# A change to a kernel

A Trainium2 kernel in Tile. Each change is traced through the code before it is run; then its result is given, and at the end why.

## The inputs

From the reference program:

~~~python
D_MODEL = 1024
BATCH = 1
SEQ = 256
DEPTH = 1
HEAD_DIM = 64
RWKV_HEADS = 8
RWKV_WIDTH = RWKV_HEADS * HEAD_DIM
MOBA_HEADS = 8
MOBA_WIDTH = MOBA_HEADS * HEAD_DIM
DECAY_LORA = 64
AAA_LORA = 64
GATE_LORA = 160
MOBA_BLOCK = 256
MOBA_TOPK = 3
Q_CHUNK = 64
ROT_DIM = HEAD_DIM // 4
ROPE_THETA = 500000.0
D_FF = 2816
CONV_WIDTH = 3
NORM_EPS = 1e-6
GN_EPS = 64e-5
N_BRANCH = 2
RWKV_IN = 3 * RWKV_WIDTH + DECAY_LORA + AAA_LORA + GATE_LORA
MOBA_IN = 3 * MOBA_WIDTH
GATE_IN = N_BRANCH * D_MODEL
IN_COLS = RWKV_IN + MOBA_IN + GATE_IN
kernel_name = 'hybrid_rwkv7_moba_convffn_block'
_drawn_inputs = setup_inputs
def setup_inputs(seed: int = 0) -> dict:
    key = jax.random.key(seed)
    ks = iter(jax.random.split(key, 32))
    L = DEPTH
    f32 = jnp.float32
    def nrm(shape, scale):
        return jax.random.normal(next(ks), shape, f32) * scale
    def unif(shape, lo, hi):
        return jax.random.uniform(next(ks), shape, f32, lo, hi)
    x = nrm((BATCH, SEQ, D_MODEL), 1.0)
    positions = jnp.broadcast_to(jnp.arange(SEQ, dtype=jnp.int32), (BATCH, SEQ))
    return {
        'x': x,
        'positions': positions,
        'norm1_g': 1.0 + nrm((L, D_MODEL), 0.02),
        'w_in': nrm((L, D_MODEL, IN_COLS), D_MODEL ** -0.5),
        'rwkv_mu': unif((L, RWKV_IN), 0.0, 1.0),
        'w_decay_up': nrm((L, DECAY_LORA, RWKV_WIDTH), 0.5 * DECAY_LORA ** -0.5),
        'decay_bias': unif((L, RWKV_WIDTH), -6.5, -1.5),
        'w_aaa_up': nrm((L, AAA_LORA, RWKV_WIDTH), 0.5 * AAA_LORA ** -0.5),
        'aaa_bias': nrm((L, RWKV_WIDTH), 0.1),
        'w_gate_up': nrm((L, GATE_LORA, RWKV_WIDTH), GATE_LORA ** -0.5),
        'rwkv_k_k': 0.85 + nrm((L, RWKV_WIDTH), 0.05),
        'rwkv_k_a': 1.0 + nrm((L, RWKV_WIDTH), 0.05),
        'rwkv_r_k': nrm((L, RWKV_HEADS, HEAD_DIM), 0.1),
        'rwkv_ln_g': 1.0 + nrm((L, RWKV_WIDTH), 0.02),
        'rwkv_ln_b': nrm((L, RWKV_WIDTH), 0.02),
        'q_norm_g': 1.0 + nrm((L, HEAD_DIM), 0.02),
        'k_norm_g': 1.0 + nrm((L, HEAD_DIM), 0.02),
        'w_branch_a': nrm((L, RWKV_WIDTH, D_MODEL), RWKV_WIDTH ** -0.5),
        'w_branch_b': nrm((L, MOBA_WIDTH, D_MODEL), MOBA_WIDTH ** -0.5),
        'w_out': nrm((L, D_MODEL, D_MODEL), D_MODEL ** -0.5),
        'norm2_g': 1.0 + nrm((L, D_MODEL), 0.02),
        'w_ffn_up': nrm((L, D_MODEL, 2 * D_FF), D_MODEL ** -0.5),
        'ffn_conv_w': nrm((L, CONV_WIDTH, D_FF), CONV_WIDTH ** -0.5),
        'ffn_conv_b': nrm((L, D_FF), 0.02),
        'w_ffn_down': nrm((L, D_FF, D_MODEL), D_FF ** -0.5),
    }
def setup_inputs(seed=0):
    import zlib
    import numpy as np
    out = dict(_drawn_inputs(seed))
    spreads = {}
    factors = {'norm1_g': 3.945,
     'w_decay_up': 8.0,
     'aaa_bias': 4.131,
     'rwkv_k_k': 30.566,
     'rwkv_k_a': 2.938,
     'rwkv_ln_g': 60.685,
     'rwkv_ln_b': 57.073,
     'q_norm_g': 29.251,
     'k_norm_g': 28.695,
     'norm2_g': 11.317,
     'ffn_conv_b': 16.134}
    for name, (base, spread) in spreads.items():
        noise = np.random.default_rng([zlib.crc32(name.encode()), seed]).standard_normal(out[name].shape)
        drawn = base * np.exp(spread * noise) if base else spread * noise
        out[name] = jnp.asarray(drawn.astype(out[name].dtype))
    for name, factor in factors.items():
        out[name] = (out[name] * factor).astype(out[name].dtype)
    return out
~~~

## The kernel

This version passes the check below. Parts that the changes do not touch are left out, as marked.

~~~python
import math
from contextlib import ExitStack
import numpy as np
import concourse.bass as bass
import concourse.tile as tile
from concourse import mybir
F32 = mybir.dt.float32
F32R = mybir.dt.float32r
I32 = mybir.dt.int32
AF = mybir.ActivationFunctionType
OP = mybir.AluOpType
AX = mybir.AxisListType
PSUM = bass.MemoryType.PSUM
DRAM = bass.MemoryType.DRAM
S = 256
D = 1024
H = 8
N = 64
CW = 512
DFF = 2816
RWKV_IN = 1824
MOBA0 = RWKV_IN
GATE0 = RWKV_IN + 3 * CW
ROT = 16
HALF = 8
NORM_EPS = 1e-6
GN_EPS = 64e-5
SLACK = {"chain": 1.7, "att": 1.4, "lv1": 2.5, "gn": 2.0}
DEC = math.exp(-0.5)
NEG = -3.0e38
def body(tc, x, positions, norm1_g, w_in, rwkv_mu, w_decay_up, decay_bias, w_aaa_up,
         aaa_bias, w_gate_up, k_k, k_a, r_k, ln_g, ln_b, q_norm_g, k_norm_g, w_branch_a,
         w_branch_b, w_out, norm2_g, w_up, conv_w, conv_b, w_down, out):
    nc = tc.nc
    act, dve, pool, pe = nc.scalar, nc.vector, nc.gpsimd, nc.tensor
    ctx = ExitStack()
    with ctx:
        cst = ctx.enter_context(tc.tile_pool(name="cst", bufs=1))
        wp = ctx.enter_context(tc.tile_pool(name="wp", bufs=1))
        sb = ctx.enter_context(tc.tile_pool(name="sb", bufs=1))
        ps = ctx.enter_context(tc.tile_pool(name="ps", bufs=1, space=PSUM))
        dr = ctx.enter_context(tc.tile_pool(name="dr", bufs=1, space=DRAM))
        joined = [False]
        NB4, NRAW, NHI, NLO = 10, 4, 4, 3
        def b8(name, shape):
            return sb.tile(shape, F32, name=name, tag="b8", bufs=5)
        def b4(name, shape=(128, 4, 256), dt=F32):
            return sb.tile(list(shape), dt, name=name, tag="b4", bufs=NB4)
        def by(name, shape=(128, 4, 256), dt=F32):
            return cst.tile(list(shape), dt, name=name, tag="by", bufs=4)
        def t1(name, shape=(128, 256), dt=F32):
            return sb.tile(list(shape), dt, name=name, tag="c1", bufs=8)
        def b2(name, shape, dt=F32):
            return sb.tile(shape, dt, name=name, tag="b2", bufs=9)
        def acc(name="acc"):
            return ps.tile([128, 512], F32, name=name, tag="acc", bufs=3)
        def chp(name="ch"):
            return ps.tile([128, 512], F32, name=name, tag="ch", bufs=3)
        def atp(name="at"):
            return ps.tile([128, 512], F32, name=name, tag="at", bufs=2)
        xr = x.rearrange("b s d -> (b s) d")
        def load_x():
            xs = []
            for t in range(2):
                xt = b4("x").rearrange("p a b -> p (a b)")
                for cs in (slice(0, 512), slice(512, 1024)):
                    nc.sync.dma_start(xt[:, cs], xr[t * 128:(t + 1) * 128, cs])
                xs.append(xt)
            return xs
        def rows(ap, n):
            return ap.rearrange("o d -> (o d)").rearrange("(n c) -> n c", c=128)
        p0 = t1("p0", (8, 128))
        p1 = t1("p1", (51, 128))
        p2 = t1("p2", (88, 128))
        mu1 = rwkv_mu[0]
        rk1 = r_k[0].rearrange("h n -> (h n)").rearrange("(n c) -> n c", c=128)
        x_sb = load_x()
        AR = b8("AR", [128, 16, 2, 64])
        ones = cst.tile([128, 512], mybir.dt.bfloat16, name="ones")
        idle = acc("idle")
        def keep_warm(n):
            for _ in range(n):
                pe.matmul(idle, ones[:, 0:128], ones, start=True, stop=True)
        jp = t1("jp", (128, 128), I32)
        jl = t1("jl", (128, 2, 64), I32)
        ident = cst.tile([128, 128], F32, name="ident")
        eps1 = cst.tile([128, 2], F32, name="eps1")
        warm = cst.tile([128, 1], F32, name="warm")
        gmask = cst.tile([128, 128], F32, name="gmask")
        bones = cst.tile([128, 128], F32, name="bones")
        rowf = cst.tile([128, 1], F32, name="rowf")
        cmask = cst.tile([128, 128], F32, name="cmask")
        rst = cst.tile([128, 4 * S], mybir.dt.bfloat16, name="rst")
        def late_consts():
            pool.memset(rst, 1.0)
            pool.memset(rst.rearrange("p (c i) -> p c i", i=64)[:, :, 0:1], 0.0)
            pool.memset(wgu[0:96, 1], 0.0)
            pool.memset(bones, 0.0)
            for q in range(2):
                pool.memset(bones[64 * q:64 * q + 64, 64 * q:64 * q + 64], 1.0)
            pool.tensor_scalar(gmask[:, 0:64], jl[:, 0], 0.0, None, op0=OP.is_gt)
            pool.tensor_scalar(gmask[:, 64:128], jl[:, 1], 0.0, None, op0=OP.is_ge)
            pool.tensor_scalar(cmask, jp, 0.0, NEG, op0=OP.is_gt, op1=OP.mult)
        def masks():
            dve.tensor_reduce(rowf, ident.rearrange("p (a b c) -> p a b c", a=4, b=2)[:, :, 1, :],
                              axis=AX.XY, op=OP.add)
        par = cst.tile([128, 59], F32, name="par")
        cpar = cst.tile([128, 88], F32, name="cpar")
        G1, MU, DB, AB, KK_, KA, RK, LG, LB, G2 = 0, 8, 23, 27, 31, 35, 39, 43, 47, 51
        omm = cst.tile([128, 15], F32, name="omm")
        omka = cst.tile([128, 4], F32, name="omka")
        def late_params():
            pt = atp("pt")
            pe.transpose(pt[:, 0:51], p1, ident[:51, :51])
            pe.transpose(pt[:, 64:152], p2, ident[:88, :88])
            dve.tensor_copy(par[:, 8:59], pt[:, 0:51])
            dve.tensor_copy(cpar, pt[:, 64:152])
            dve.tensor_scalar(omm, par[:, MU:MU + 15], -1.0, 1.0, op0=OP.mult, op1=OP.add)
            dve.tensor_scalar(omka, par[:, KA:KA + 4], -1.0, 1.0, op0=OP.mult, op1=OP.add)
        def col(i):
            return par[:, i:i + 1]
        wdu = cst.tile([128, CW], F32, name="wdu")
        wgu = cst.tile([128, 2, CW], F32, name="wgu")
        gqk = cst.tile([128, 2, 64], F32, name="gqk")
        posi = sb.tile([128, 2], I32, name="posi")
        loads, at_ = [], 0
        for r, n in ((mu1[0:1792].rearrange("(n c) -> n c", c=128), 14),
                     (mu1[1696:1824].rearrange("(n c) -> n c", c=128), 1),
                     (rows(decay_bias, 4), 4), (rows(aaa_bias, 4), 4), (rows(k_k, 4), 4), (rows(k_a, 4), 4),
                     (rk1, 4), (rows(ln_g, 4), 4), (rows(ln_b, 4), 4), (rows(norm2_g, 8), 8)):
            loads.append((p1[at_:at_ + n], r))
            at_ += n
        loads += [(p2[0:66], conv_w[0].rearrange("w (n c) -> (w n) c", c=128)), (p2[66:88], rows(conv_b, 22)),
                  (wdu[0:64], w_decay_up[0]), (wdu[64:128], w_aaa_up[0]),
                  (wgu[:, 0], w_gate_up[0, 0:128]), (wgu[96:128, 1], w_gate_up[0, 128:160])]
        for i, g in enumerate((q_norm_g, k_norm_g)):
            loads.append((gqk[:, i], bass.AP(tensor=g.tensor, offset=g.offset, ap=[[0, 128], [1, 64]])))
        loads.append((posi, positions[0].rearrange("(t p) -> p t", p=128)))
        def small_loads(n):
            for _ in range(n):
                nc.gpsimd.dma_start(*loads.pop(0))
        last_exp, last_tanh = [], []
        trig = cst.tile([128, 2, 2, HALF], F32, name="trig")
        def rope_tables():
            ang = sb.tile([128, 2, 2, HALF], F32, name="ang")
            posf = sb.tile([128, 2], F32, name="posf")
            dve.tensor_copy(posf, posi)
            inv = sb.tile([128, HALF], F32, name="inv")
# ... lines 149 to 153 left out
            turns = sb.tile([128, 2, 2, HALF], F32, name="turns")
            MAGIC = 12582912.0
            dve.tensor_scalar(turns[:, 0], ang[:, 0], 1.0 / (2 * math.pi), None, op0=OP.mult)
            dve.tensor_scalar(turns[:, 1], turns[:, 0], 0.25, None, op0=OP.add)
            dve.tensor_scalar(turns, turns, MAGIC, None, op0=OP.add)
            dve.tensor_scalar(turns, turns, MAGIC, None, op0=OP.subtract)
            c1 = 6.28125
            c2 = float(np.float32(round((2 * math.pi - c1) * 2 ** 20) / 2 ** 20))
# ... lines 162 to 165 left out
            dve.tensor_scalar(ang[:, 1], ang[:, 1], math.pi / 2, None, op0=OP.add)
            dve.tensor_scalar(ang, ang, 3.1415925, -3.1415925, op0=OP.min, op1=OP.max)
            with tc.issue_after(last_exp[0]):
                act.activation(trig, ang, AF.Sin)
        queue, raws, halves, ready = [], [], [], []
        def load_next(first=False):
            if queue:
                ap = queue.pop(0)
                k, c = ap.shape[1], ap.shape[2]
                raw = wp.tile([128, 1024], F32, name="raw", tag="raw", bufs=NRAW)
                rv = raw[:, :k * c].rearrange("p (k c) -> p k c", k=k)
                for ks in ((slice(0, 2), slice(2, 4)) if first else (slice(0, k),)):
                    nc.sync.dma_start(rv[:, ks], ap[:, ks])
                raws.append((raw, k, c))
        nhi = [0]
        def split_hi():
            if raws:
                nhi[0] += 1
                eng = dve if nhi[0] in (4, 5, 6) else act
                raw, k, c = raws.pop(0)
                hi = wp.tile([128, 1024], F32R, name="whi", tag="whi", bufs=NHI)
                if eng is act:
                    act.copy(hi[:, :k * c], raw[:, :k * c])
                else:
                    eng.tensor_copy(hi[:, :k * c], raw[:, :k * c])
                halves.append((raw, hi, k, c))
        def split_lo(eng=dve):
            if halves:
                raw, hi, k, c = halves.pop(0)
                n = k * c
                lo = wp.tile([128, 1024], F32R, name="wlo", tag="wlo", bufs=NLO)
                eng.tensor_tensor(lo[:, :n], raw[:, :n], hi[:, :n].bitcast(F32), op=OP.subtract)
                ready.append((hi[:, :n].rearrange("p (k c) -> p k c", k=k),
                              lo[:, :n].rearrange("p (k c) -> p k c", k=k)))
                load_next()
        def weights(n=1):
            w = ready.pop(0)
            for _ in range(n):
                split_lo()
                split_hi()
            return w
        win = w_in[0].rearrange("(k p) c -> p k c", p=128)
        def run(gen):
            for _ in gen:
                pass
        def wst(o, n, xh, xl):
            nk, k0 = xh.shape[1], 0
            while k0 < nk:
                wh, wl = weights()
                kb = wh.shape[1]
                for m in range(n):
                    om, ms = o[:, m * 256:m * 256 + 256], slice(m * 128, m * 128 + 128)
                    for k in range(kb):
                        pe.matmul(om, wh[:, k, ms], xh[:, k0 + k], start=k0 + k + m == 0, stop=False,
                                  skip_group_check=True)
                        pe.matmul(om, wh[:, k, ms], xl[:, k0 + k], start=False, stop=False,
                                  skip_group_check=True)
                    for k in range(kb):
                        pe.matmul(om, wl[:, k, ms], xh[:, k0 + k], start=False,
                                  stop=k0 + k == nk - 1 and m == n - 1, skip_group_check=True)
                    yield 0.33 * kb, 0
                k0 += kb
        def xst(ps_, xh, xl, ahead=False):
            nk, k0 = xh.shape[1], 0
            kb = 1024 // ps_[0].shape[1]
            while k0 < nk:
                wh, wl = weights({nk - 2 * kb: 2, nk - kb: 0}.get(k0, 1) if ahead else 1)
                kb = wh.shape[1]
                for t in range(2):
                    ts = slice(t * 128, t * 128 + 128)
                    for k in range(kb):
                        K = k0 + k
                        pe.matmul(ps_[t], xh[:, K, ts], wh[:, k], start=K == 0, stop=False)
                        pe.matmul(ps_[t], xl[:, K, ts], wh[:, k], start=False, stop=False)
                    for k in range(kb):
                        K = k0 + k
                        pe.matmul(ps_[t], xh[:, K, ts], wl[:, k], start=False, stop=K == nk - 1)
                    yield 0.65 * kb, 0
                k0 += kb
# ... lines 245 to 248 left out
        def kh(ap, c0, n):
            kb = 1024 // n
            return [ap[:, k:k + kb, c0:c0 + n] for k in range(0, ap.shape[1], kb)]
        queue += kh(win, 1536, 256) + kh(win, 1696, 128)
        for c, n in ((512, 256), (768, 256), (0, 256), (256, 256), (MOBA0, CW), (1024, 256), (1280, 256),
                     (MOBA0 + CW, CW), (GATE0 + D, 256), (MOBA0 + 2 * CW, CW), (GATE0 + D + 256, 256),
                     (GATE0 + D + 512, 256), (GATE0 + D + 768, 256)):
            queue += kh(win, c, n)
        for j in range(4):
            queue += kh(win, GATE0 + 256 * j, 256)
        for br in (1, 0):
            for j in range(4):
                queue += kh(wb[br], 256 * j, 256)
        WCUT = (0, 512, 1024)
        for c0, c1 in zip(WCUT, WCUT[1:]):
            queue += kh(wo, c0, c1 - c0)
        for j in range(11):
            queue += kh(wu, 256 * j, 256) + kh(wu, DFF + 256 * j, 256)
            if j:
                queue += [wd[:, 2 * j - 2:2 * j - 1, :], wd[:, 2 * j - 1:2 * j, :]]
        queue += [wd[:, 20:21, :], wd[:, 21:22, :]]
        hx = cst.tile([128, 8, 2, S], F32R, name="hx", tag="hx")
        hh, hl = hx[:, :, 0], hx[:, :, 1]
        def first_steps():
            for i in range(NRAW):
                load_next(i == 0)
            dve.memset(ones, 1.0)
            dve.memset(eps1[:, 0:1], NORM_EPS)
            dve.memset(eps1[:, 1:2], GN_EPS)
            keep_warm(8)
            nc.scalar.dma_start(p0, rows(norm1_g, 8))
            pool.iota(jp, pattern=[[1, 128]], base=0, channel_multiplier=-1)
            pool.tensor_scalar(ident, jp, 0.0, None, op0=OP.is_equal)
            for q in range(2):
                pool.iota(jl[64 * q:64 * q + 64], pattern=[[0, 2], [1, 64]], base=0, channel_multiplier=-1)
            small_loads(11)
            act.activation(warm, eps1[:, 0:1], AF.Sqrt)
            ss = sb.tile([128, 2, 2], F32, name="ss1")
            rs = sb.tile([128, 2], F32, name="rs1")
            pts = [(chp if j < 3 else atp)("xt").rearrange("p (k t c) -> p k t c", k=2, t=2) for j in range(4)]
            def at(k):
                return pts[k // 4 * 2 + k % 2][:, k % 4 // 2]
            for t in range(2):
                xn = [b2("xn1", [128, 512]) for _ in range(2)]
                for hf in range(2):
                    act.activation(xn[hf], x_sb[t][:, hf * 512:hf * 512 + 512], AF.Square,
                                   accum_out=ss[:, t, hf:hf + 1])
                    if hf == 0:
                        dve.tensor_scalar(ss[:, t, 0:1], ss[:, t, 0:1], 1.0 / D, NORM_EPS,
                                          op0=OP.mult, op1=OP.add)
                act.activation(rs[:, t:t + 1], ss[:, t, 1:2], AF.Sqrt, scale=1.0 / D, bias=ss[:, t, 0:1])
                dve.reciprocal(rs[:, t:t + 1], rs[:, t:t + 1])
                for hf in range(2):
                    src = x_sb[t][:, hf * 512:hf * 512 + 512]
                    if t and hf:
                        act.activation(xn[hf], src, AF.Copy, scale=rs[:, t:t + 1])
                    else:
                        dve.tensor_scalar(xn[hf], src, rs[:, t:t + 1], None, op0=OP.mult)
                if t == 0:
                    pt = atp("pt")
                    pe.transpose(pt[:, 0:8], p0, ident[:8, :8])
                    keep_warm(2)
                    dve.tensor_copy(par[:, 0:8], pt[:, 0:8])
                for k in (0, 2, 1, 3, 4, 6, 5, 7):
                    pe.transpose(at(k)[:, t], xn[k // 4][:, k % 4 * 128:k % 4 * 128 + 128], ident)
                if t == 0:
                    keep_warm(2)
            def high(k):
                act.activation(hh[:, k], at(k).rearrange("p t c -> p (t c)"), AF.Copy, scale=col(G1 + k))
            def low(k):
                dve.scalar_tensor_tensor(hl[:, k], at(k).rearrange("p t c -> p (t c)"), col(G1 + k),
                                         hh[:, k].bitcast(F32), op0=OP.mult, op1=OP.subtract)
            raw, k, c = raws.pop(0)
            hi = wp.tile([128, 1024], F32R, name="whi", tag="whi", bufs=NHI)
            halves.append((raw, hi, k, c))
            for k in range(6):
                high(k)
            for k in range(2):
                dve.tensor_copy(hi[:, k * 512:k * 512 + 512], raw[:, k * 512:k * 512 + 512])
                low(k)
            split_lo(pool)
            small_loads(len(loads))
            split_hi()
            high(6)
            high(7)
            for k in range(2, 8):
                low(k)
            split_lo()
            split_hi()
            p = acc()
            for b in range(2):
                w, wl = ready.pop(0)
                for k in range(4):
                    K = 4 * b + k
                    for i, xx in enumerate((hh, hl)):
                        for m in range(2):
                            pe.matmul(p[:, m * 256:m * 256 + 256], w[:, k, m * 128:m * 128 + 128], xx[:, K],
                                      start=K + i + m == 0, stop=False, skip_group_check=True)
                for k in range(4):
                    for m in range(2):
                        pe.matmul(p[:, m * 256:m * 256 + 256], wl[:, k, m * 128:m * 128 + 128],
                                  hh[:, 4 * b + k], start=False, stop=b == 1 and k == 3 and m == 1,
                                  skip_group_check=True)
            late_params()
            split_lo()
            split_hi()
            act.activation(warm, eps1[:, 0:1], AF.Sigmoid)
            late_consts()
            return p
        E = mybir.EngineType
        with tc.manual_schedule(engines={E.PE, E.Activation, E.DVE, E.Pool}):
            p = first_steps()
        def shift(dst, p, i):
            act.activation(dst, p, AF.Copy, scale=omm[:, i:i + 1])
            dve.scalar_tensor_tensor(dst[:, 1:S], p[:, 0:S - 1], col(MU + i), dst[:, 1:S],
                                     op0=OP.mult, op1=OP.add)
        def proj2():
            p = acc()
            yield from wst(p, 2, hh, hl)
            return p
        def now(gen):
            while True:
                try:
                    next(gen)
                except StopIteration as e:
                    return e.value
        xwa = t1("xwa")
        xg = b2("xg", [128, 2, S])
        shift(xwa, p[:, 0:256], 12)
        act.activation(xwa[0:64], xwa[0:64], AF.Tanh)
        shift(xg[:, 0], p[:, 256:512], 13)
        p = acc()
        run(wst(p, 1, hh, hl))
        shift(xg[:, 1], p[:, 0:256], 14)
        def flat(t):
            return t.rearrange("p a b -> p (a b)")
        def ch16(t):
            return t.rearrange("p a (c i) -> p (a c) i", i=64)
        def ch4(t):
            return t.rearrange("p a (c i) -> p a c i", i=64)
        def bsl(q):
            return slice(64 * (1 - q), 64 * (1 - q) + 64)
        def half(q):
            return slice(64 * q, 64 * q + 64)
        zs = {}
        done = {}
        yah = []
        PAR = ((0, half(0)), (1, half(1)))
        QA = ((0, 0), (1, 1), (0, 1), (1, 0))
        def gslot(ct, c=0):
            return 8 * (ct % 2) + 4 * (ct // 2) + c
        def proj4(nm, i0):
            z = b4("z" + nm)
            for j in range(2):
                p = yield from proj2()
                for i in range(2):
                    shift(z[:, 2 * j + i], p[:, i * 256:(i + 1) * 256], i0 + 2 * j + i)
            zs[nm] = z
        def need(nm, d):
            while nm not in d:
                yield 0, 0.5
        def chain():
            sg, av, kp = b4("sg"), b4("av"), b4("kp")
            pw = [[(chp if j else atp)() for _ in range(2)] for j in range(2)]
            for ct in range(4):
                for n, lo_ in enumerate((0, 64)):
                    pe.matmul(pw[ct // 2][n][:, ct % 2 * 256:ct % 2 * 256 + 256],
                              wdu[lo_:lo_ + 64, ct * 128:(ct + 1) * 128],
                              xwa[lo_:lo_ + 64], start=True, stop=True)
            for ct in range(4):
# ... lines 419 to 424 left out
            L = by("L")
# ... lines 426 to 432 left out
            PC = cst.tile([128, 4, 4], F32, name="PC")
# ... lines 434 to 469 left out
            KB = cst.tile([128, 2112], F32, name="KB", tag="KB")
            def kbv(q, a):
                return KB[:, 64 * q:64 * q + 2048].rearrange("p (u a i) -> p u a i", a=2, i=64)[:, :, a]
            def kb(q, u):
                return KB[half(q), 128 * u + 64 * q:128 * u + 64 * q + 128]
# ... lines 475 to 489 left out
            G = [b8(f"G{q}", [128, 16, 128]) for q in range(2)]
            d1 = dr.tile([128, 256], F32, name="d1")
            d2 = dr.tile([8, 2, 16, 256], F32, name="d2")
            Tb = sb.tile([128, 16, 16], F32, name="Tb")
            def banks(nm):
                return [[(chp if j else atp)(nm) for _ in range(2)] for j in range(2)]
# ... lines 496 to 530 left out
            tmp = sb.tile([128, 64], F32, name="tmp")
# ... lines 532 to 541 left out
            X = b4("X", (128, 16, 64))
# ... lines 543 to 558 left out
            VU = b8("VU", [128, 4, 2, 4, 64])
# ... lines 560 to 604 left out
            def quad(side, h):
                return slice(64 * side + 32 * h, 64 * side + 32 * h + 32)
            def two_banks(nm, n):
                return [chp(nm)[:, 0:8 * n].rearrange("p (u n) -> p u n", n=n) for _ in range(2)]
# ... lines 609 to 616 left out
            P = b2("P", [128, 2, 8, 32])
# ... lines 618 to 649 left out
            P = b2("P", [128, 2, 8, 32])
# ... lines 651 to 665 left out
            def group_norm():
                for c in range(4):
# ... lines 668 to 670 left out
                    st = sb.tile([128, 3, 4], F32, name="st", tag="st", bufs=2)
# ... lines 672 to 701 left out
                def two(nm):
                    return [chp(nm).rearrange("p (a n) -> p a n", a=8) for _ in range(2)]
# ... lines 704 to 755 left out
        def finish_qk(p, i, t):
# ... lines 757 to 762 left out
            r2 = sb.tile([128, 8], F32, name="r2", tag="r2", bufs=2)
# ... lines 764 to 769 left out
            ro = sb.tile([128, 4, 8, HALF], F32, name="ro", tag="ro", bufs=2)
# ... lines 771 to 779 left out
        def flat3(t):
            return t.rearrange("p h n -> p (h n)")
        def attention():
# ... lines 783 to 797 left out
            sc1 = cst.tile([128, 2112], F32, name="sc1", tag="KB")[:, 0:2048].rearrange("p (h k) -> p h k", k=256)
# ... lines 799 to 812 left out
            def softmax(t, j, nh, sc):
                nk = 128 * (t + 1)
                mx = sb.tile([128, nh], F32, name="mx", tag="mx", bufs=2)
                dve.tensor_reduce(mx, sc, axis=AX.X, op=OP.max)
                dve.tensor_scalar(mx, mx, -0.125, None, op0=OP.mult)
                sm = sb.tile([128, nh], F32, name="sm", tag="sm", bufs=2)
                for h in range(nh):
                    act.activation(sc[:, h], sc[:, h], AF.Exp, scale=0.125, bias=mx[:, h:h + 1],
                                   accum_out=sm[:, h:h + 1])
                dve.reciprocal(sm, sm)
                dve.tensor_tensor(sc, sc, sm[:, :, None].to_broadcast([128, nh, nk]), op=OP.mult)
            def turned_w(t, j, nh, sc):
                pTs = []
                for g in range(2):
                    pp = atp("ppt")
                    pT = b2("pT", [128, 512])
                    for i in range(4):
                        h, b = g * nh // 2 + i // (t + 1), i % (t + 1)
                        pe.transpose(pp[:, i * 128:i * 128 + 128], sc[:, h, b * 128:b * 128 + 128], ident)
                    act.copy(pT, pp)
                    pTs.append(pT)
                return pTs
            def weighted(t, pTs):
                po = atp("po").rearrange("p (i c) -> p i c", i=4)
                for ct in range(4):
                    for b in range(t + 1):
                        for q, hs in PAR:
                            n = (2 * ct + q) * (t + 1) + b
                            pe.matmul(po[hs, ct], qkv[2][:, b, 2 * ct + q],
                                      pTs[n // 4][:, n % 4 * 128:n % 4 * 128 + 128],
                                      start=ct + b == 0, stop=ct == 3 and b == t, skip_group_check=True)
                hv = ybh[:, :, t * 128:t * 128 + 128]
                act.copy(hv, po)
                dve.tensor_tensor(ybl[:, :, t * 128:t * 128 + 128], po, hv.bitcast(F32), op=OP.subtract)
# ... lines 847 to 864 left out
        def gates(br, j):
            if j % 2 == 0:
                gt2 = b4("gt", (128, 2, 512))
                gts[br][j:j + 2] = gt2[:, 0], gt2[:, 1]
            p = yield from proj2()
            last_tanh[:] = [act.activation(gts[br][j], p, AF.Tanh, scale=0.5).ins]
        mhl = []
        def branch(br, yh, yl):
            for j in range(4):
                p = acc()
                yield from wst(p, 2, yh, yl)
                gt = gts[br][j]
                dve.scalar_tensor_tensor(gt, gt, 1.0, p, op0=OP.add, op1=OP.mult)
                if br == 0:
                    mh, ml = mhl
                    dve.tensor_tensor(gt, gt, gts[1][j], op=OP.add)
                    hv = mh[:, 2 * j:2 * j + 2].rearrange("p a c -> p (a c)")
                    act.activation(hv, gt, AF.Copy, scale=0.5)
                    dve.scalar_tensor_tensor(ml[:, 2 * j:2 * j + 2].rearrange("p a c -> p (a c)"),
                                             gt, 0.5, hv.bitcast(F32), op0=OP.mult, op1=OP.subtract)
        def bulk():
            yield from proj4("k", 4)
            yield from proj4("r", 0)
            def attention_input(i):
                qkv.append(b4("qkv", (128, 2, 8, 64)))
                ps_ = [acc(), acc()]
                yield from xst(ps_, hh, hl)
                for t in range(2):
                    finish_qk(ps_[t], i, t)
# ... lines 894 to 911 left out
        while threads:
            th = next((h for h in threads if h[2] <= now_t), None)
            if th is None:
                th = min(threads, key=lambda h: h[2])
                now_t = th[2]
            try:
# ... lines 918 to 922 left out
            except StopIteration:
                done[th[0]] = True
                threads.remove(th)
        x_sb = load_x()
        mhl += [sb.tile([128, 8, S], F32R, name=n, tag="b8", bufs=5) for n in ("mh", "ml")]
        run(branch(0, *yah))
        mh, ml = mhl
        hx = cst.tile([128, 8, 2, S], F32R, name="hx", tag="hx")
        hh, hl = hx[:, :, 0], hx[:, :, 1]
        ss = sb.tile([128, 2, 2], F32, name="ss2")
        rs = sb.tile([128, 2], F32, name="rs2")
        rsb = t1("rsb")
        def turned(k0, k1):
            for k in range(k0, k1, 2):
                p = (chp if k < 6 else atp)("xt").rearrange("p (k t c) -> p k t c", k=2, t=2)
                for t in range(2):
                    for i in range(2):
                        pe.transpose(p[:, i, t], x_sb[t][:, (k + i) * 128:(k + i) * 128 + 128], ident)
                for i in range(2):
                    pk = p[:, i].rearrange("p t c -> p (t c)")
                    a = act.activation(hh[:, k + i], pk, AF.Copy, scale=col(G2 + k + i)).ins
                    d = dve.scalar_tensor_tensor(hl[:, k + i], pk, col(G2 + k + i), hh[:, k + i].bitcast(F32),
                                                 op0=OP.mult, op1=OP.subtract).ins
            return a, d
        for i, (c0, c1) in enumerate(zip(WCUT, WCUT[1:])):
            cs = slice(c0, c1)
            ps_ = [acc()[:, 0:c1 - c0] for _ in range(2)]
            run(xst(ps_, mh, ml, c1 == D))
            for t in range(2):
                dve.tensor_tensor(x_sb[t][:, cs], x_sb[t][:, cs], ps_[t], op=OP.add)
            mid = turned(c0 // 128, c1 // 128)
            with tc.issue_after(mid[0]):
                for t in range(2):
                    junk = b2("junk", [128, 512])
                    act.activation(junk[:, 0:c1 - c0], x_sb[t][:, cs], AF.Square, accum_out=ss[:, t, i:i + 1])
        def token_scale():
            rx = t1("rx2", (128, 2, 128))
            p = atp("prs")
            for t in range(2):
                dve.tensor_reduce(rs[:, t:t + 1], ss[:, t], axis=AX.X, op=OP.add)
            act.activation(rs, rs, AF.Sqrt, scale=1.0 / D, bias=eps1[:, 0:1])
            dve.reciprocal(rs, rs)
            dve.tensor_copy(rx, rs[:, :, None].to_broadcast([128, 2, 128]))
            for t in range(2):
                pe.transpose(p[:, t * 128:t * 128 + 128], rx[:, t], ident)
            act.copy(rsb, p[:, 0:S])
        def up():
            ps_ = [acc(), acc()]
            for k0 in (0, 4):
                wh, wl = weights()
                for m in range(2):
                    ms = slice(m * 128, m * 128 + 128)
                    for k in range(4):
                        pe.matmul(ps_[m], wh[:, k, ms], hx[:, k0 + k].rearrange("p a s -> p (a s)"),
                                  start=k0 + k == 0, stop=False, skip_group_check=True)
                    for k in range(4):
                        pe.matmul(ps_[m][:, 0:S], wl[:, k, ms], hh[:, k0 + k], start=False,
                                  stop=k0 + k == 7, skip_group_check=True)
            return ps_
        def summed(dst, p):
            dve.tensor_reduce(dst, p.rearrange("p (a s) -> p s a", a=2), axis=AX.X, op=OP.add)
        def down(j, hb):
            for i in range(2):
                wh, wl = weights()
                st = j == 0 and i == 0
                for f in range(4):
                    t, hf = divmod(f, 2)
                    ts = slice(t * 128, t * 128 + 128)
                    cs = slice(hf * 512, hf * 512 + 512)
                    pe.matmul(fin[f], hb[:, 0, i, ts], wh[:, 0, cs], start=st, stop=False,
                              skip_group_check=f == 3)
                    pe.matmul(fin[f], hb[:, 1, i, ts], wh[:, 0, cs], start=False, stop=False,
                              skip_group_check=f == 3)
                    pe.matmul(fin[f], hb[:, 0, i, ts], wl[:, 0, cs], start=False, stop=False,
                              skip_group_check=f == 3)
        prev = []
        for j in range(11):
            hb = b4("hb", (128, 2, 2, 256), F32R)
            if j == 0:
                with tc.issue_after(mid[0]), tc.issue_after(mid[1]):
                    pa = up()
                    token_scale()
                fin = [chp("f0"), chp("f1"), chp("f2"), atp("f3")]
            else:
                pa = up()
# ... lines 1008 to 1054 left out
_INS = ['x', 'positions', 'norm1_g', 'w_in', 'rwkv_mu', 'w_decay_up', 'decay_bias', 'w_aaa_up',
# ... lines 1056 to 1058 left out
def kernel(**inputs):
# ... lines 1060 to 1063 left out
    for name in _INS:
        a = np.ascontiguousarray(inputs[name])
        arrays[f"in_{name}_dram"] = a
        args.append(nc.dram_tensor(f"in_{name}_dram", a.shape, mybir.dt.from_np(a.dtype),
                                   kind="ExternalInput").ap())
    args.append(nc.dram_tensor("out_0_dram", (1, S, D), F32, kind="ExternalOutput").ap())
# ... lines 1070 to 1074 left out
~~~

## The check

Each version is built for the chip and then run in the instruction-level simulator with its race detector on. The run must end, and the outputs must be finite and agree with the reference within bounds. A version can fail by a data race, a semaphore race, a deadlock, NaN or inf, wrong values, a read of memory that it has not written, or a refusal by the build. The simulator fills memory that was never written with NaN and refuses most reads of bytes that still belong to an earlier tile. Tile gives a tile its slot at its first write; tiles of one tag take their slots in the order in which the code first writes them, while other ready work may be reordered; a deadlock over slots is found when the kernel is built.

## Change 1, to the kernel above

~~~diff
--- before.py
+++ after.py
@@ -59,28 +59,25 @@
         def atp(name="at"):
             return ps.tile([128, 512], F32, name=name, tag="at", bufs=2)
         xr = x.rearrange("b s d -> (b s) d")
-        def load_x():
+        def load_x(eng):
             xs = []
             for t in range(2):
                 xt = b4("x").rearrange("p a b -> p (a b)")
                 for cs in (slice(0, 512), slice(512, 1024)):
-                    nc.sync.dma_start(xt[:, cs], xr[t * 128:(t + 1) * 128, cs])
+                    eng[t].dma_start(xt[:, cs], xr[t * 128:(t + 1) * 128, cs])
                 xs.append(xt)
             return xs
         def rows(ap, n):
             return ap.rearrange("o d -> (o d)").rearrange("(n c) -> n c", c=128)
         p0 = t1("p0", (8, 128))
-        p1 = t1("p1", (51, 128))
-        p2 = t1("p2", (88, 128))
+        p1 = t1("p1", (43, 128))
+        p2 = t1("p2", (96, 128))
         mu1 = rwkv_mu[0]
         rk1 = r_k[0].rearrange("h n -> (h n)").rearrange("(n c) -> n c", c=128)
-        x_sb = load_x()
+        x_sb = load_x((nc.sync, nc.scalar))
+        nc.sync.dma_start(p0, rows(norm1_g, 8))
         AR = b8("AR", [128, 16, 2, 64])
         ones = cst.tile([128, 512], mybir.dt.bfloat16, name="ones")
-        idle = acc("idle")
-        def keep_warm(n):
-            for _ in range(n):
-                pe.matmul(idle, ones[:, 0:128], ones, start=True, stop=True)
         jp = t1("jp", (128, 128), I32)
         jl = t1("jl", (128, 2, 64), I32)
         ident = cst.tile([128, 128], F32, name="ident")
@@ -104,19 +101,21 @@
         def masks():
             dve.tensor_reduce(rowf, ident.rearrange("p (a b c) -> p a b c", a=4, b=2)[:, :, 1, :],
                               axis=AX.XY, op=OP.add)
-        par = cst.tile([128, 59], F32, name="par")
-        cpar = cst.tile([128, 88], F32, name="cpar")
-        G1, MU, DB, AB, KK_, KA, RK, LG, LB, G2 = 0, 8, 23, 27, 31, 35, 39, 43, 47, 51
+        par = cst.tile([128, 51], F32, name="par")
+        cpar = cst.tile([128, 96], F32, name="cpar")
+        G1, MU, DB, AB, KK_, KA, RK, LG, LB = 0, 8, 23, 27, 31, 35, 39, 43, 47
         omm = cst.tile([128, 15], F32, name="omm")
         omka = cst.tile([128, 4], F32, name="omka")
         def late_params():
             pt = atp("pt")
-            pe.transpose(pt[:, 0:51], p1, ident[:51, :51])
-            pe.transpose(pt[:, 64:152], p2, ident[:88, :88])
-            dve.tensor_copy(par[:, 8:59], pt[:, 0:51])
-            dve.tensor_copy(cpar, pt[:, 64:152])
+            pe.transpose(pt[:, 0:43], p1, ident[:43, :43])
+            dve.tensor_copy(par[:, 8:51], pt[:, 0:43])
             dve.tensor_scalar(omm, par[:, MU:MU + 15], -1.0, 1.0, op0=OP.mult, op1=OP.add)
             dve.tensor_scalar(omka, par[:, KA:KA + 4], -1.0, 1.0, op0=OP.mult, op1=OP.add)
+        def mlp_params():
+            pt = atp("pt")
+            pe.transpose(pt[:, 0:96], p2, ident[:96, :96])
+            dve.tensor_copy(cpar, pt[:, 0:96])
         def col(i):
             return par[:, i:i + 1]
         wdu = cst.tile([128, CW], F32, name="wdu")
@@ -127,15 +126,16 @@
         for r, n in ((mu1[0:1792].rearrange("(n c) -> n c", c=128), 14),
                      (mu1[1696:1824].rearrange("(n c) -> n c", c=128), 1),
                      (rows(decay_bias, 4), 4), (rows(aaa_bias, 4), 4), (rows(k_k, 4), 4), (rows(k_a, 4), 4),
-                     (rk1, 4), (rows(ln_g, 4), 4), (rows(ln_b, 4), 4), (rows(norm2_g, 8), 8)):
+                     (rk1, 4), (rows(ln_g, 4), 4), (rows(ln_b, 4), 4)):
             loads.append((p1[at_:at_ + n], r))
             at_ += n
-        loads += [(p2[0:66], conv_w[0].rearrange("w (n c) -> (w n) c", c=128)), (p2[66:88], rows(conv_b, 22)),
-                  (wdu[0:64], w_decay_up[0]), (wdu[64:128], w_aaa_up[0]),
+        loads += [(wdu[0:64], w_decay_up[0]), (wdu[64:128], w_aaa_up[0]),
                   (wgu[:, 0], w_gate_up[0, 0:128]), (wgu[96:128, 1], w_gate_up[0, 128:160])]
         for i, g in enumerate((q_norm_g, k_norm_g)):
             loads.append((gqk[:, i], bass.AP(tensor=g.tensor, offset=g.offset, ap=[[0, 128], [1, 64]])))
         loads.append((posi, positions[0].rearrange("(t p) -> p t", p=128)))
+        loads += [(p2[0:66], conv_w[0].rearrange("w (n c) -> (w n) c", c=128)), (p2[66:88], rows(conv_b, 22)),
+                  (p2[88:96], rows(norm2_g, 8))]
         def small_loads(n):
             for _ in range(n):
                 nc.gpsimd.dma_start(*loads.pop(0))
@@ -168,11 +168,14 @@
             with tc.issue_after(last_exp[0]):
                 act.activation(trig, ang, AF.Sin)
         queue, raws, halves, ready = [], [], [], []
-        def load_next(first=False):
-            if queue:
+        skipped = [0]
+        def load_next(first=False, early=False):
+            if skipped[0]:
+                skipped[0] -= 1
+            elif queue:
                 ap = queue.pop(0)
                 k, c = ap.shape[1], ap.shape[2]
-                raw = wp.tile([128, 1024], F32, name="raw", tag="raw", bufs=NRAW)
+                raw = b4("raw", (128, 1024)) if early else wp.tile([128, 1024], F32, name="raw", tag="raw", bufs=NRAW)
                 rv = raw[:, :k * c].rearrange("p (k c) -> p k c", k=k)
                 for ks in ((slice(0, 2), slice(2, 4)) if first else (slice(0, k),)):
                     nc.sync.dma_start(rv[:, ks], ap[:, ks])
@@ -181,7 +184,7 @@
         def split_hi():
             if raws:
                 nhi[0] += 1
-                eng = dve if nhi[0] in (4, 5, 6) else act
+                eng = act
                 raw, k, c = raws.pop(0)
                 hi = wp.tile([128, 1024], F32R, name="whi", tag="whi", bufs=NHI)
                 if eng is act:
@@ -270,24 +273,31 @@
         hx = cst.tile([128, 8, 2, S], F32R, name="hx", tag="hx")
         hh, hl = hx[:, :, 0], hx[:, :, 1]
         def first_steps():
-            for i in range(NRAW):
-                load_next(i == 0)
+            for i in range(2 * NRAW):
+                load_next(i == 0, early=i >= NRAW)
+                if i == 2:
+                    for _ in range(3):
+                        nc.sync.dma_start(*loads.pop(8))
+            skipped[0] = NRAW
             dve.memset(ones, 1.0)
             dve.memset(eps1[:, 0:1], NORM_EPS)
             dve.memset(eps1[:, 1:2], GN_EPS)
+            p = acc("idle")
+            def keep_warm(n):
+                for _ in range(n):
+                    pe.matmul(p, ones[:, 0:128], ones, start=True, stop=True)
             keep_warm(8)
-            nc.scalar.dma_start(p0, rows(norm1_g, 8))
             pool.iota(jp, pattern=[[1, 128]], base=0, channel_multiplier=-1)
             pool.tensor_scalar(ident, jp, 0.0, None, op0=OP.is_equal)
             for q in range(2):
                 pool.iota(jl[64 * q:64 * q + 64], pattern=[[0, 2], [1, 64]], base=0, channel_multiplier=-1)
-            small_loads(11)
+            small_loads(8)
             act.activation(warm, eps1[:, 0:1], AF.Sqrt)
             ss = sb.tile([128, 2, 2], F32, name="ss1")
             rs = sb.tile([128, 2], F32, name="rs1")
-            pts = [(chp if j < 3 else atp)("xt").rearrange("p (k t c) -> p k t c", k=2, t=2) for j in range(4)]
+            bk = [b("xt") for b in (chp, chp, chp, atp, atp, acc, acc)]
             def at(k):
-                return pts[k // 4 * 2 + k % 2][:, k % 4 // 2]
+                return bk[min(k, 6)][:, 0 if k < 7 else 256:256 if k < 7 else 512]
             for t in range(2):
                 xn = [b2("xn1", [128, 512]) for _ in range(2)]
                 for hf in range(2):
@@ -305,53 +315,63 @@
                     else:
                         dve.tensor_scalar(xn[hf], src, rs[:, t:t + 1], None, op0=OP.mult)
                 if t == 0:
-                    pt = atp("pt")
-                    pe.transpose(pt[:, 0:8], p0, ident[:8, :8])
+                    pt = bk[5][:, 256:264]
+                    pe.transpose(pt, p0, ident[:8, :8])
                     keep_warm(2)
-                    dve.tensor_copy(par[:, 0:8], pt[:, 0:8])
-                for k in (0, 2, 1, 3, 4, 6, 5, 7):
-                    pe.transpose(at(k)[:, t], xn[k // 4][:, k % 4 * 128:k % 4 * 128 + 128], ident)
+                    dve.tensor_copy(par[:, 0:8], pt)
+                for k in (0, 1, 2, 3, 4, 6, 7, 5):
+                    pe.transpose(at(k)[:, t * 128:t * 128 + 128], xn[k // 4][:, k % 4 * 128:k % 4 * 128 + 128],
+                                 ident)
                 if t == 0:
                     keep_warm(2)
             def high(k):
-                act.activation(hh[:, k], at(k).rearrange("p t c -> p (t c)"), AF.Copy, scale=col(G1 + k))
+                if k in (1, 3):
+                    dve.tensor_scalar(hh[:, k], at(k), col(G1 + k), None, op0=OP.mult)
+                else:
+                    act.activation(hh[:, k], at(k), AF.Copy, scale=col(G1 + k))
             def low(k):
-                dve.scalar_tensor_tensor(hl[:, k], at(k).rearrange("p t c -> p (t c)"), col(G1 + k),
-                                         hh[:, k].bitcast(F32), op0=OP.mult, op1=OP.subtract)
-            raw, k, c = raws.pop(0)
-            hi = wp.tile([128, 1024], F32R, name="whi", tag="whi", bufs=NHI)
-            halves.append((raw, hi, k, c))
-            for k in range(6):
+                dve.scalar_tensor_tensor(hl[:, k], at(k), col(G1 + k), hh[:, k].bitcast(F32),
+                                         op0=OP.mult, op1=OP.subtract)
+            w = []
+            for b, eng in enumerate((pool, dve)):
+                raw, k, c = raws.pop(0)
+                hi = wp.tile([128, 1024], F32R, name="whi", tag="whi", bufs=NHI)
+                lo = wp.tile([128, 1024], F32R, name="wlo", tag="wlo", bufs=NLO)
+                w.append((raw, hi, lo))
+            def parts(b, eng, low_):
+                raw, hi, lo = w[b]
+                for i in range(2):
+                    cs = slice(512 * i, 512 * i + 512)
+                    if low_:
+                        eng.tensor_tensor(lo[:, cs], raw[:, cs], hi[:, cs].bitcast(F32), op=OP.subtract)
+                    else:
+                        eng.tensor_copy(hi[:, cs], raw[:, cs])
+            parts(0, pool, False)
+            for k in (0, 1, 2, 3):
                 high(k)
-            for k in range(2):
-                dve.tensor_copy(hi[:, k * 512:k * 512 + 512], raw[:, k * 512:k * 512 + 512])
+            parts(1, dve, False)
+            for k in (4, 5, 6, 7):
+                high(k)
+            parts(0, pool, True)
+            parts(1, pool, True)
+            for k in range(8):
                 low(k)
-            split_lo(pool)
-            small_loads(len(loads))
             split_hi()
-            high(6)
-            high(7)
-            for k in range(2, 8):
-                low(k)
+            split_hi()
+            split_lo()
             split_lo()
             split_hi()
-            p = acc()
-            for b in range(2):
-                w, wl = ready.pop(0)
-                for k in range(4):
-                    K = 4 * b + k
-                    for i, xx in enumerate((hh, hl)):
-                        for m in range(2):
-                            pe.matmul(p[:, m * 256:m * 256 + 256], w[:, k, m * 128:m * 128 + 128], xx[:, K],
-                                      start=K + i + m == 0, stop=False, skip_group_check=True)
+            def first(b, lo_, xx):
+                wv = w[b][lo_ + 1].rearrange("p (k c) -> p k c", k=4)
                 for k in range(4):
                     for m in range(2):
-                        pe.matmul(p[:, m * 256:m * 256 + 256], wl[:, k, m * 128:m * 128 + 128],
-                                  hh[:, 4 * b + k], start=False, stop=b == 1 and k == 3 and m == 1,
+                        pe.matmul(p[:, m * 256:m * 256 + 256], wv[:, k, m * 128:m * 128 + 128], xx[:, 4 * b + k],
+                                  start=lo_ + b + k + m == 0 and xx is hh, stop=lo_ + b + k + m == 6,
                                   skip_group_check=True)
+            for b, lo_, xx in ((0, 0, hh), (1, 0, hh), (0, 0, hl), (0, 1, hh), (1, 0, hl), (1, 1, hh)):
+                first(b, lo_, xx)
             late_params()
-            split_lo()
-            split_hi()
+            small_loads(len(loads))
             act.activation(warm, eps1[:, 0:1], AF.Sigmoid)
             late_consts()
             return p
@@ -923,7 +943,8 @@
             except StopIteration:
                 done[th[0]] = True
                 threads.remove(th)
-        x_sb = load_x()
+        mlp_params()
+        x_sb = load_x((nc.sync, nc.sync))
         mhl += [sb.tile([128, 8, S], F32R, name=n, tag="b8", bufs=5) for n in ("mh", "ml")]
         run(branch(0, *yah))
         mh, ml = mhl
@@ -940,8 +961,8 @@
                         pe.transpose(p[:, i, t], x_sb[t][:, (k + i) * 128:(k + i) * 128 + 128], ident)
                 for i in range(2):
                     pk = p[:, i].rearrange("p t c -> p (t c)")
-                    a = act.activation(hh[:, k + i], pk, AF.Copy, scale=col(G2 + k + i)).ins
-                    d = dve.scalar_tensor_tensor(hl[:, k + i], pk, col(G2 + k + i), hh[:, k + i].bitcast(F32),
+                    a = act.activation(hh[:, k + i], pk, AF.Copy, scale=cpar[:, 88 + k + i:89 + k + i]).ins
+                    d = dve.scalar_tensor_tensor(hl[:, k + i], pk, cpar[:, 88 + k + i:89 + k + i], hh[:, k + i].bitcast(F32),
                                                  op0=OP.mult, op1=OP.subtract).ins
             return a, d
         for i, (c0, c1) in enumerate(zip(WCUT, WCUT[1:])):
~~~

### Trace

1. Hunks in order.
 - `load_x(eng)`: x on two queues; `p1` 43 rows, `p2` 96 rows (tag c1); `p0` load moved to `nc.sync`; the separate `idle` acc tile goes.
 - `par` 51 columns, `cpar` 96; `late_params` loses p2; new `mlp_params` (one `at` bank).
 - `loads` reordered, norm2_g now in `p2[88:96]`.
 - `load_next`: `skipped` counter, `early` raws in tag b4.
 - `split_hi` always on ACT.
 - `first_steps`: 8 preloads, three `loads.pop(8)`, `p = acc("idle")`, seven banks `bk`, highs on DVE/ACT, `parts`, three `split_hi` and two `split_lo` before the matmuls, `first`.
 - Tail: `mlp_params()`, `load_x((nc.sync, nc.sync))`, scale from `cpar[:, 88 + k + i:...]`.

2. Parameter rows. p1 takes 14+1+7*4 = 43 rows, nine entries, indices 0 to 8. `par[:, 8:51]` has 43 columns; LB=47 ends at 50. Are all p1 rows loaded before `late_params`? `loads.pop(8)` three times takes ln_b, then wdu[0:64], then wdu[64:128]. `small_loads(8)` takes indices 0 to 7. All 43 rows are written. The rest (wgu two, gqk two, posi, p2 three) go through `small_loads(len(loads))`. p2 is 66+22+8 = 96 rows, matching `ident[:96, :96]` and `cpar`. The column for norm2 chunk k is 88+k, last 95. Conv columns 0 to 87 keep their numbers. `mlp_params` stands before `turned` and before the FFN, so cpar is written before these reads. G2 has no remaining printed use.

3. PSUM in `first_steps`. ch: bk0..2; at: bk3, bk4; acc: p, bk5, bk6. That is 3, 2 and 3 slots, exactly the `bufs`. `at(5)` = bk5[0:256], `at(6)` = bk6[0:256], `at(7)` = bk6[256:512], and pt = bk5[256:264] is disjoint from at(5). PE transposes k=5 last, in the bank DVE reads for `par[:, 0:8]`; Tile orders same-bank accesses of two engines. In bk6 the transposes share a bank, but the Trainium skill's PSUM page says that `first_mm` clears bits, not data, and nothing accumulates there. DVE highs 1, 3 and ACT highs sit in different banks. The next `at` tile, in `late_params`, needs bk3 after `high(3)`/`low(3)`, both earlier. Closed.

4. Accumulation into p. `keep_warm` leaves every bit of the bank set. The first real matmul, (b0, lo0, k0, m0, hh), has `start` true: 0==0 and `xx is hh`, the same object. That clears the bank, so m=1 overwrites its own half and later ones add. For (0,0,hl), k=m=0, `xx is hh` is false, so no second clear. `stop` needs lo_+b+k+m==6: only 1+1+3+1 in the last call. The six calls give hi*hh, hi*hl, lo*hh for both b, the old sum. `w[b][lo_ + 1]` is hi for 0, lo for 1. Closed.

5. Weight queue. Preloaded raws 0..7: 1536 (two pieces), 1696 (one, kb=8), 512 (two), 768 (two), the first piece of 0. w takes 0 and 1. Three `split_hi` take 2, 3, 4; two `split_lo` make 2, 3 ready. `run(wst(p, 1, hh, hl))` pops raw 2, the 128-wide one: right. State then: ready 2, halves 1, raws 3, skipped 2.
 `weights` trip 1: ready 2, halves 1, raws 2, skipped 1. Trip 2: raws 1, skipped 0. Trip 3: a load gives raws 2, then `split_hi` gives 1. Steady state: ready 2, halves 1, raws 1. Does `ready.pop(0)` ever meet an empty list? Each `weights(1)` replaces its pop, and `weights(2)` then `weights(0)` balance. At the end four more pops follow the state with an empty queue: 2+1+1. Nothing is lost or reordered, since a skip leaves `queue` alone. Prefetch is shallower, which is speed only.

6. Early raws are `[128, 1024]` F32, 4096 bytes like other b4 tiles. x two + raw four = 6 of 10. They are released by `split_lo` on the trips above and the one after them. zk, sg, av, kp would bring the four raws to 8. Later b4 tiles come after the splits that free the raws. No SBUF growth: par -32 bytes, cpar +32.

7. lo slots, NLO=3. lo0 and lo1 belong to w; the two `split_lo` need lo2 and lo3, so lo3 waits for lo0, whose last reader `first(0, 1, hh)` is later in the program. Is that a cycle? DVE order: all `low(k)`, lo2, lo3, then the copies of `late_params`. PE before and including `first(0,1,hh)` needs hh, hl, hi0, hi1, lo0, all of them before lo3 on DVE, or on ACT and Pool ahead of anything blocked. So PE proceeds and lo3 follows. NHI=4: hi0..hi3, then the third `split_hi` needs hi0, read by Pool's `parts(0, pool, True)` and `first(0,0,hl)`. ACT has only this copy and the Sigmoid warm-up behind it. No engine waits on another in a loop, provided that `manual_schedule` fixes order per engine, as its set of engines suggests. If it walked one global order, the slot would never free; this residue stays open.

8. Steady slots: popped w plus ready 2 = 3 lo; w, 2 ready, 1 half = 4 hi: full, but fits. In the second w_out pass (kb=2) at k0=4, `weights(2)` leaves w plus ready 3 = 4 lo and 5 hi, each over by one. The fourth lo waits for the matmuls of that w, which need only mh, ml, acc banks and finished halves, none behind the blocked DVE or ACT copy. Tile may schedule the ready PE work first. At k0=6 `weights(0)` restores ready 2. The later `up()` under `issue_after(mid[...])` starts from the steady state. No cycle.

9. c1 slots. p2 is now written late in `first_steps` and read only in `mlp_params`, after the threads. It holds one of 8 slots across chain and attention, so 7 serve there. p0, p1, jp, jl are done by `late_consts`; xwa takes one. The other c1 users are in chain lines left out, so their peak cannot be counted. `rsb` and `rx2` come after p2's release.

10. Operand legality. `pool.tensor_copy(hi, raw)` and Pool subtraction touch SBUF only. `dve.tensor_scalar(hh[:, k], at(k), col(...))` reads one PSUM tensor and an SBUF `[128, 1]` scalar, writing SBUF. x through `nc.scalar` is a plain DMA of one dtype. `pool.memset(wgu[0:96, 1])` and the load of `wgu[96:128, 1]` are disjoint. `mlp_params` reads p2 after its three DMAs, a dependency Tile carries.

11. Weighing. Arithmetic, indices, flags and bank counts agree. The riskiest new access is the fourth wlo tile written before `first(0, 1, hh)` has read the first; it closes on PE needing nothing that follows it on DVE. What remains is a possible slot deadlock at build, from that place or from p2 held in c1. Neither follows from the printed lines, so a pass is forecast.

Verdict before the run: it passes the check (chance of passing: 72 in 100).

### Result

The version passed the check.

## Why change 1 passed

A near version produced NaN or inf:

~~~text
NonfiniteError: pt_282 has 512 nan elements, 9.30232558139535%
~~~

From that version to this one:

~~~diff
--- before.py
+++ after.py
@@ -277,6 +277,6 @@
                 load_next(i == 0, early=i >= NRAW)
                 if i == 2:
-                    for _ in range(2):
-                        nc.sync.dma_start(*loads.pop(9))
+                    for _ in range(3):
+                        nc.sync.dma_start(*loads.pop(8))
             skipped[0] = NRAW
             dve.memset(ones, 1.0)
~~~

The easiest place to break is the split of the parameter loads between queues. `late_params` runs `pe.transpose(pt[:, 0:43], p1, ident[:43, :43])`, while `small_loads(len(loads))` comes after it. All nine p1 entries, indices 0 to 8, must therefore be issued earlier. `for _ in range(3)` with `nc.sync.dma_start(*loads.pop(8))` takes the last one, ln_b, and then both wdu halves. `small_loads(8)` takes indices 0 to 7.

The near version popped index 9 twice. That took only the wdu halves and left ln_b at index 8, beyond the reach of `small_loads(8)`. Its load was issued only after `late_params`, so the four rows `p1[39:43]` were unwritten when transposed. Four rows of 128 give 512 elements. The transposed block has 43 * 128 = 5504, and 512/5504 is 9.302 %, exactly the message for `pt_282`.

The rule comes from the check's description: never-written memory is NaN. The order of the loads comes from the code.

The sum in p also holds: one `start`, guarded by `xx is hh`, follows the warm-up matmuls in that bank, so their data is overwritten.

On a chip. No chip run of this version is shown, and a pass in the simulator leaves that open.

The trace in hindsight. The forecast was right, and step 2 decided it: it followed `loads.pop(8)` through ln_b and both wdu halves, counted `small_loads(8)` over indices 0 to 7, and so closed the exact fault of the near version. Steps 3 and 4 recount correctly: 3, 2 and 3 PSUM slots, one `start`, one `stop`. Step 7 left open whether `manual_schedule` fixes order per engine, a guess about the builder, and step 9 rested on left-out lines for the peak of tag c1. The pass settles both only so far as no slot deadlock arises in this build.

To carry over. When loads are popped from a shared list by index and count, write out the list after each pop and check that every row of a tile is loaded before the first instruction that reads the whole tile.
